# A change to a kernel

A Trainium2 kernel in raw Bass. Each change is traced through the code before it is run; then its result is given, and at the end why.

## The inputs

From the reference program:

~~~python
D_MODEL = 1024
BATCH = 1
SEQ = 256
DEPTH = 1
HEAD_DIM = 64
N_HEADS = D_MODEL // HEAD_DIM
N_HEADS_MOBA = N_HEADS // 2
N_HEADS_DIL = N_HEADS - N_HEADS_MOBA
MOBA_BLOCK = 256
MOBA_TOPK = 3
Q_BLOCK = 128
DILATED_BRANCHES = ((128, 1), (512, 4), (2048, 16))
D_FF = ((8 * D_MODEL // 3 + 255) // 256) * 256
ROPE_THETA = 10000.0
RMS_EPS = 1e-6
NEG_INF = -1e30
ATTN_SCALE = 1.0 / math.sqrt(HEAD_DIM)
kernel_name = "hybrid_moba_dilated_parallel_heads"
_drawn_inputs = setup_inputs
def setup_inputs(seed: int = 0) -> dict:
    key = jax.random.key(seed)
    ks = jax.random.split(key, 12)
    f32 = jnp.float32
    x = jax.random.normal(ks[0], (BATCH, SEQ, D_MODEL), f32)
    attn_norm = 1.0 + 0.02 * jax.random.normal(ks[1], (D_MODEL,), f32)
    w_in = jax.random.normal(ks[2], (D_MODEL, 3 * D_MODEL), f32) * D_MODEL ** -0.5
    moba_out_norm = 1.0 + 0.02 * jax.random.normal(ks[3], (N_HEADS_MOBA * HEAD_DIM,), f32)
    dil_out_norm = 1.0 + 0.02 * jax.random.normal(ks[4], (N_HEADS_DIL * HEAD_DIM,), f32)
    w_out = jax.random.normal(ks[5], (D_MODEL, D_MODEL), f32) * D_MODEL ** -0.5
    ffn_norm = 1.0 + 0.02 * jax.random.normal(ks[6], (D_MODEL,), f32)
    w_gate = jax.random.normal(ks[7], (D_MODEL, D_FF), f32) * D_MODEL ** -0.5
    w_up = jax.random.normal(ks[8], (D_MODEL, D_FF), f32) * D_MODEL ** -0.5
    w_down = jax.random.normal(ks[9], (D_FF, D_MODEL), f32) * D_FF ** -0.5
    final_norm = 1.0 + 0.02 * jax.random.normal(ks[10], (D_MODEL,), f32)
    return {"x": x, "attn_norm": attn_norm, "w_in": w_in,
            "moba_out_norm": moba_out_norm, "dil_out_norm": dil_out_norm,
            "w_out": w_out, "ffn_norm": ffn_norm, "w_gate": w_gate,
            "w_up": w_up, "w_down": w_down, "final_norm": final_norm}
def setup_inputs(seed=0):
    import zlib
    import numpy as np
    out = dict(_drawn_inputs(seed))
    spreads = {}
    factors = {'moba_out_norm': 5.565, 'dil_out_norm': 5.325, 'ffn_norm': 4.907, 'final_norm': 2.935}
    for name, (base, spread) in spreads.items():
        noise = np.random.default_rng([zlib.crc32(name.encode()), seed]).standard_normal(out[name].shape)
        drawn = base * np.exp(spread * noise) if base else spread * noise
        out[name] = __import__('jax').numpy.asarray(drawn.astype(out[name].dtype))
    for name, factor in factors.items():
        out[name] = (out[name] * factor).astype(out[name].dtype)
    return out
~~~

## The kernel

This version passes the check below. Parts that the changes do not touch are left out, as marked.

~~~python
import concourse.bass as bass
from concourse import mybir
from contextlib import ExitStack
SEQ, D_MODEL, HEAD_DIM, D_FF = 256, 1024, 64, 2816
EPS = 1e-6
MEAN_SCALE = D_MODEL ** -0.5
P = 128
SH = SEQ // P
KT = D_MODEL // P
NB = 512
GW = D_MODEL // 2
GH = GW // HEAD_DIM
HPAIRS = GH // 2
WARM = 8
SINGLES = KT
RING = 12
QUAD = 4
NQ = RING // QUAD
FC = 256
NCH = D_FF // FC
FT = FC // P
QKV_BLOCKS = 6 * KT
# ... lines 23 to 28 left out
FIRST_QUADS = 2
OUT_BLOCKS = KT * D_MODEL // NB
GU_BLOCKS = KT
DOWN_BLOCKS = FT * D_MODEL // NB
STEP_BLOCKS = GU_BLOCKS + DOWN_BLOCKS
FFN0 = QKV_BLOCKS + OUT_BLOCKS
STEP1 = FFN0 + GU_BLOCKS
# ... lines 36 to 53 stand in the diff
MASK_W = P + SEQ
C_END = C_MASK + 2 * MASK_W
G_ATTN, G_MIX, G_FFN, G_END = 0, KT, 2 * KT, 3 * KT
FRONT_W = 480
# ... lines 58 to 152 left out
def build(nc, x, first, weights, gains, final_norm, table, out):
# ... lines 154 to 156 left out
    with ctx:
        def sb(name, shape, dt=f32):
# ... lines 159 to 165 stand in the diff
        x_hi = sb("x_hi", [P, KT, SEQ], f32r)
# ... lines 167 to 174 stand in the diff
        rope_b = sb("rope_b", [P, GW])
# ... lines 176 to 190 stand in the diff
        rsum_squares = sb("rsum_squares", [P, 2 * SH, SQ])
        rsums = sb("rsums", [P, 2, SH, GH])
        gain = sb("gain", [P, G_END])
        warm_out = sb("warm_out", [P, 2])
# ... lines 195 to 198 left out
        rstd = sb("rstd", [P, 10])
# ... lines 200 to 203 left out
        turned_sums = nc.dram_tensor("turned_sums", (2 * SH, SQ, P), f32, kind="Internal")
        o_squares, o_halves = rot[:, 1, 0, :], rot[:, 1, 1, 0:SEQ]
# ... lines 206 to 212 stand in the diff
            first_dst.append(room[:, word:word + width])
            for k in row_blocks:
                first_x[k] = room[:, word:word + SEQ]
                word += SEQ
            for b in blocks:
# ... lines 218 to 227 stand in the diff
        in_x = [sem(f"in_x{s}") for s in range(SH)]
        x0_hi = sem("x0_hi")
# ... lines 230 to 237 left out
        hi_ready = sem("hi_ready")
        lo_ready = sem("lo_ready")
        hi_single = sem("hi_single")
        lo_single = sem("lo_single")
        blk_done = sem("blk_done")
        xt_pe = sem("xt_pe")
        xt_hi = sem("xt_hi")
        xt_lo = sem("xt_lo")
# ... lines 246 to 251 left out
        in_p = [sem(f"in_p{i}") for i in range(LANDINGS)]
# ... lines 253 to 256 left out
        scored = sem("scored")
        max_ready = sem("max_ready")
        exp_done = sem("exp_done")
        valued = sem("valued")
# ... lines 261 to 265 left out
        o_squared = sem("o_squared")
# ... lines 267 to 270 left out
        ot_lo = sem("ot_lo")
        sq_done = sem("sq_done")
        consts_ready = sem("consts_ready")
# ... lines 274 to 287 stand in the diff
        fin_ready = sem("fin_ready")
        fin_dve = sem("fin_dve")
# ... lines 290 to 296 left out
        def _(sp):
            def pair(q, pos, h):
                first = 2 * h
                sp.dma_start(raw[:, pos * QUAD + first:pos * QUAD + first + 2, :].rearrange("p b n -> p (b n)"),
                             weights[bass.ds(q - FIRST_QUADS, 1), :, first * NB:(first + 2) * NB]
                             .rearrange("q p n -> (q p) n")).then_inc(raw_full[2 * pos + h], 16)
# ... lines 303 to 315 left out
            for pos in range(1, NQ):
                for h in range(2):
                    sp.wait_ge(lo_ready, 2 * pos + h + 1)
                    pair(NQ + pos, pos, h)
            sp.dma_start(tab[:, C_MASK:C_END], table[:, C_MASK:C_END]).then_inc(in_mask, 16)
            def ring_quad(r, pos):
                for h in range(2):
# ... lines 323 to 335 stand in the diff
                             rsum_squares[:, n, :]).then_inc(out_sums[n], 16)
            def sums_back(n):
                sp.wait_ge(out_sums[n], 16)
                if n < SH:
                    sp.wait_ge(turned, 6)
                else:
                    sp.wait_ge(o_ready, n - 1)
# ... lines 343 to 345 left out
            def item(it):
                kind, n = it
                if kind == "place":
# ... lines 349 to 351 left out
                    for i in range(JS):
                        sp.dma_start(*place(n, i)).then_inc(in_p[n % LANDINGS], 16)
# ... lines 354 to 357 left out
            for r in range(2, HR):
                for pos in range(NQ):
# ... lines 360 to 379 stand in the diff
            sp.wait_ge(fin_dve, 2)
            sp.dma_start(out[0, P:2 * P, NB:2 * NB], normed[:, 1, 1, :]).then_inc(out_sent, 16)
# ... lines 382 to 389 stand in the diff
            def x_turn(j):
                dst = bank[4 + j]
                for a in range(2):
                    for s in range(SH):
                        kt = 2 * j + a
                        ins = pe.transpose(dst[:, a * SEQ + s * P:a * SEQ + (s + 1) * P],
                                           xs[:, s, kt * P:(kt + 1) * P], ident)
                ins.then_inc(xt_pe, 1)
            def item(it):
                kind = it[0]
                if kind == "turn":
                    _, g, qk_i, s = it
# ... lines 402 to 529 left out
            for i in range(QKV_BLOCKS, FFN0, QUAD):
                for h in range(SH * QUAD):
                    out_block(i + h % QUAD, h // QUAD)
# ... lines 533 to 601 stand in the diff
                        pe.wait_ge(lo_ready, FFN0 // 2 + k // 2 + 1)
# ... lines 603 to 609 stand in the diff
                    first_chunk(k, s)
                if k == 1:
                    item(("ffnturn", 2))
                    item(("ffnturn", 3))
# ... lines 614 to 624 stand in the diff
            act.wait_ge(warm_ready, 1)
            act.activation(warm_out[:, 0:1], warm[:, 0:1], ACT.Exp)
            def ring_loads(p):
                return 16 * (p // (RING // 2) + (0 if p % (RING // 2) < SINGLES // 2 else 1))
            def split_hi(slot, pos, loads, done):
                act.wait_ge(raw_full[pos], loads)
                if done is not None:
                    act.wait_ge(blk_done, done)
                act.activation(w_hi[:, slot:slot + 2, :], raw[:, slot:slot + 2, :], ACT.Copy).then_inc(hi_ready, 1)
# ... lines 634 to 636 left out
            def split_pair(p):
                split_hi(2 * p % RING, p % (RING // 2), ring_loads(p), 2 * p - 10 if p >= RING // 2 else None)
# ... lines 639 to 674 left out
            def item(it):
# ... lines 676 to 725 left out
                elif kind == "place":
# ... lines 727 to 730 left out
                    for i in range(JS):
                        act.dma_start(*place(T, i)).then_inc(in_p[T % LANDINGS], 16)
# ... lines 733 to 736 left out
            for i in range(FFN0):
                for it in ACT_PLAN.get(i, []):
# ... lines 739 to 786 stand in the diff
                sum_squares(xs[:, s, cols], cols.stop - cols.start, dst[:, 8 + s:9 + s], MEAN_SCALE)
            def finish(n):
                act.wait_ge(rstd_ready, rstd_count["final"])
                act.wait_ge(gained, n + 1)
                act.activation(normed[:, 0, n, :], normed[:, 0, n, :], ACT.Copy,
                               scale=rstd[:, 8:9]).then_inc(fin_ready, 1)
# ... lines 793 to 804 left out
        def _(dve):
            dve.memset(warm[:], 0.0).then_inc(warm_ready, 1)
            dve.memset(rsums[:], 1.0).then_inc(inverted, 1)
            def split_lo(slot, ready):
                dve.wait_ge(hi_ready, ready)
                dve.tensor_tensor(w_lo[:, slot:slot + 2, :], raw[:, slot:slot + 2, :],
                                  w_hi[:, slot:slot + 2, :].bitcast(f32), ALU.subtract).then_inc(lo_ready, 1)
            def split_pair(p):
                split_lo(2 * p % RING, p + 1)
# ... lines 814 to 859 left out
            def item(it):
# ... lines 861 to 934 left out
                elif kind == "residual":
                    g, n = it[1] // 2, it[1] % 2
                    dve.wait_ge(blk_done, QKV_BLOCKS + 8 * g + 4 * n + 4)
                    for s in range(SH):
# ... lines 939 to 941 left out
                        cols = xs[:, s, n * NB:(n + 1) * NB]
                        dve.scalar_tensor_tensor(cols, bank[2 * n + s][:], rstd[:, 2 + 2 * g + s:3 + 2 * g + s], cols,
                                                 ALU.mult, ALU.add).then_inc(res_done, 1)
                elif kind == "ffnturn":
                    ffn_turn(it[1])
            for i in range(FFN0):
                for it in DVE_PLAN.get(i, []):
# ... lines 949 to 1005 stand in the diff
                dve.tensor_tensor(xs[:, s, at], src[:, cols], xs[:, s, at], ALU.add).then_inc(res_done, 1)
            def with_gain(s, n, cols, done):
                at = slice(n * NB + cols.start, n * NB + cols.stop)
                dve.wait_ge(res_done, done)
# ... lines 1010 to 1028 stand in the diff
            dve.tensor_tensor_reduce(out=normed[:, 1, 1, right], in0=last, in1=last, scale=1.0 / D_MODEL,
                                     scalar=ms[:, 0:1], op0=ALU.mult, op1=ALU.add,
                                     accum_out=ms[:, 1:2]).then_inc(ms_end, 1)
            dve.wait_ge(rstd_ready, rstd_count["final"] + 1)
            dve.scalar_tensor_tensor(normed[:, 1, 1, right], last, rstd[:, 9:10], gain_out[:, NB + NH:2 * NB],
                                     ALU.mult, ALU.mult).then_inc(fin_dve, 1)
# ... lines 1035 to 1038 left out
        def _(pool):
# ... lines 1040 to 1060 left out
            def add_squares(n):
# ... lines 1062 to 1065 left out
                pool.tensor_tensor(o_sums[:, n % 2, :], o_halves[:, 0:P], o_halves[:, P:SEQ],
                                   ALU.add).then_inc(o_added, 1)
            def inverse_rms_of_o(g):
                c = slice(2 + 2 * g, 4 + 2 * g)
                pool.wait_ge(o_msq, g + 1)
                pool.tensor_tensor(rstd[:, c], msq[:, c], neg_half[:, c], ALU.pow).then_inc(rstd_ready, 1)
            for g in range(2):
                add_squares(2 * g)
# ... lines 1074 to 1079 stand in the diff
def kernel(**inputs):
    import numpy as np
# ... lines 1082 to 1107 left out
    get = {n: np.ascontiguousarray(a) for n, a in inputs.items()}
    def quads(w):
        return [np.concatenate(list(w[i:i + QUAD]), axis=1) for i in range(0, len(w), QUAD)]
# ... lines 1111 to 1120 left out
    def gate_up(c):
        cols = np.arange(c * FC, (c + 1) * FC)
        if c < NCH - 1:
# ... lines 1124 to 1131 stand in the diff
    loads += down(NCH - 1)
    x = get["x"]
    x_turned = x[0].T.reshape(KT, P, SEQ)
    first = np.concatenate([np.concatenate([x_turned[k] for k in row_blocks] + [qkv[b] for b in blocks], axis=1).reshape(-1)
# ... lines 1136 to 1147 left out
~~~

## The check

Each version is built for the chip and then run in the instruction-level simulator with its race detector on. The run must end, and the outputs must be finite and agree with the reference within bounds. A version can fail by a data race, a semaphore race, a deadlock, NaN or inf, wrong values, a read of memory that it has not written, or a refusal by the build. The simulator fills memory that was never written with NaN and refuses most reads of bytes that still belong to an earlier tile. The race detector takes semaphore waits and drains, with what follows from them, as order. Queue order serves between TensorE's matmuls and transposes, except in the row-tile case below; on another engine it does not order a compute instruction's write after an earlier compute instruction's read, whatever the distance. It also counts as data races, when nothing orders them, two engines on one PSUM bank and 32-partition quadrant, reads included; two matmuls from different row tiles of one tiling mode into one bank and quadrant; and two Pool instructions in which different Q7 cores both read or both write the same 16 partitions, the cores being counted from each operand's start partition. A wait on an engine's compute instruction covers its earlier compute instructions. Most reads of SBUF or PSUM bytes last written under another tensor's name are refused, padding included.

## Change 1, to the kernel above

~~~diff
--- before.py
+++ after.py
@@ -36,18 +36,28 @@
 LAG_HI, LAG_LO = 2, 4
 BLOCKS = FFN0 + NCH * STEP_BLOCKS
 PAIRS = BLOCKS // 2
-HR = (STEP1 + STEP_BLOCKS) // RING
-HI0, LO0 = (STEP1 + RING - LAG_HI) // 2, (STEP1 + RING - LAG_LO) // 2
+G_PAIRS = GU_BLOCKS // 2
+STEP1_PAIR = STEP1 // 2
+HR = STEP1 // RING
 EARLY_HI = (RING + QUAD) // 2
 TURN_BANK = (4, 5), (4, 6)
 VALUE_BANK = 7, 6
 SCORE_BANKS = (4, 5), (4, 5), (6, 7)
 NH = NB // 2
 SC_TILES = 6
+RAW_B12, RAW_B11, RAW_B21, RAW_B22, RAW_P, RAW_Q, RAW_R, RAW_S = range(8)
+H_A11, H_A22, H_A12, H_G, H_E, H_F, H_H = range(7)
+X_A21, X_A11, X_A22, X_A12 = range(4)
+FORMS_A, FORMS_B = range(RAW_B11, RAW_P + 1), range(RAW_Q, RAW_S + 1)
+PRODUCTS = {1: (H_A11, RAW_B11), 2: (H_A12, RAW_B21), 3: (H_H, RAW_B22), 4: (H_A22, RAW_S),
+            5: (H_E, RAW_P), 6: (H_F, RAW_R), 7: (H_G, RAW_Q)}
+PRODUCT_BANK = {1: 0, 2: 1, 5: 2, 3: 3, 7: 6, 6: 7, 4: 5}
+GU_BANK = 4
 COLUMNS = (0, 0), (0, 1), (1, 0), (1, 1), (0, 2), (1, 2)
 QKV_AT = {gw: n for n, gw in enumerate(COLUMNS)}
 SQUARES, LANDINGS = 3, 6
 ROOM = (LANDINGS + SQUARES) * NB + 2 * D_MODEL
+DRAW = ROOM - 8 * NB
 SQ = 32
 JS = P // SQ
 C_ID, C_KEYS, C_ROPE, C_MASK = 0, P, 2 * P, 2 * P + 2 * SH * HEAD_DIM
@@ -159,7 +169,7 @@
             return ctx.enter_context(nc.sbuf_tensor(name, shape, dt))
         def sem(name):
             return ctx.enter_context(nc.semaphore(name))
-        sb("front", [P, FRONT_W])
+        front = sb("front", [P, FRONT_W])
         raw = sb("raw", [P, RING, NB])
         w_hi = sb("w_hi", [P, RING, NB], f32r)
         w_lo = sb("w_lo", [P, RING, NB], f32r)
@@ -167,8 +177,8 @@
         x_lo = sb("x_lo", [P, KT, SEQ], f32r)
         o_hi = sb("o_hi", [P, KT, SEQ], f32r)
         o_lo = sb("o_lo", [P, KT, SEQ], f32r)
-        h_hi = sb("h_hi", [P, FT * SH, P], f32r)
-        h_lo = sb("h_lo", [P, FT * SH, P], f32r)
+        h_hi = sb("h_hi", [P, 2, 8, P], f32r)
+        h_lo = sb("h_lo", [P, 2, 8, P], f32r)
         xs = sb("xs", [P, SH, D_MODEL])
         rot = sb("rot", [P, 2, SH, GW])
         rope_a = sb("rope_a", [P, GW])
@@ -176,15 +186,15 @@
         vals = sb("vals", [P, 2, SH, GW])
         qkT_hi = sb("qkT_hi", [P, 2, HPAIRS, SEQ], f32r)
         qkT_lo = sb("qkT_lo", [P, 2, HPAIRS, SEQ], f32r)
-        qkT_first = sb("qkT_first", [P, 2, HPAIRS, P])
+        qkT_first = vals[:, 1, :, :].rearrange("p a (h s) -> p a h s", h=HPAIRS)
         probs = sb("probs", [P, 4, NB])
         room = sb("room", [P, ROOM])
         landed = room[:, 0:LANDINGS * NB].rearrange("p (l i c) -> p l i c", l=LANDINGS, i=JS)
         p_squares = room[:, LANDINGS * NB:ROOM - 2 * SH * GW].rearrange("p (l i c) -> p l i c", l=SQUARES, i=JS)
         o_sb = room[:, ROOM - 2 * SH * GW:ROOM].rearrange("p (g s d) -> p g s d", g=2, s=SH)
-        junk = sb("junk", [P, D_MODEL], bf16)
+        junk = probs[:, 0, :].bitcast(bf16)
         warm = sb("warm", [P, NB], bf16)
-        rotary = sb("rotary", [P, SH, 2 * HEAD_DIM])
+        rotary = front[:, 0:SH * 2 * HEAD_DIM].rearrange("p (s d) -> p s d", s=SH)
         tab = sb("tab", [P, C_END])
         neg_max = sb("neg_max", [P, 2, SH, GH])
         sums = sb("sums", [P, 2, SH, GH])
@@ -206,7 +216,21 @@
         o_sums = rot[:, 1, 1, SEQ:GW].rearrange("p (s t) -> p s t", s=SH)
         hid, silu = rope_a[:].rearrange("p (s f) -> p s f", s=SH), rope_b[:].rearrange("p (s f) -> p s f", s=SH)
         gain_out = vals[:, 0, :, :].rearrange("p s d -> p (s d)")
-        squares, h_turned = p_squares[:, 0, :, :], landed[:, 0, :, :]
+        h_turned, squares = landed[:, 0, :, :], landed[:, 1, :, :]
+        h_sums = room[:, 2 * NB:3 * NB].rearrange("p (x i b) -> p x i b", x=4, b=SQ)
+        up = room[:, 3 * NB:4 * NB].rearrange("p (s f) -> p s f", s=SH)
+        part_p1, part_u, part_w, part_v = probs[:, 1, :], probs[:, 2, :], probs[:, 3, :], room[:, 4 * NB:5 * NB]
+        down_raw = room[:, DRAW:ROOM].rearrange("p (b n) -> p b n", n=NB)
+        down_hi = o_hi[:].rearrange("p a s -> p (a s)").rearrange("p (b n) -> p b n", n=NB)
+        down_lo = o_lo[:].rearrange("p a s -> p (a s)").rearrange("p (b n) -> p b n", n=NB)
+        more_hi = qkT_hi[:].rearrange("p a h s -> p (a h s)").rearrange("p (b n) -> p b n", n=NB)
+        more_lo = qkT_lo[:].rearrange("p a h s -> p (a h s)").rearrange("p (b n) -> p b n", n=NB)
+        def gate_up_at(c, k, n):
+            if c % 2 == 0:
+                return tuple(w[:, QUAD + k:QUAD + k + n, :] for w in (w_hi, w_lo))
+            if k < QUAD:
+                return tuple(w[:, k:k + n, :] for w in (w_hi, w_lo))
+            return tuple(w[:, k - QUAD:k - QUAD + n, :] for w in (more_hi, more_lo))
         first_dst, first_x, first_w, word = [], {}, {}, 0
         for row_blocks, blocks in FIRST_LOADS:
             width = len(row_blocks) * SEQ + len(blocks) * NB
@@ -218,10 +242,8 @@
                 first_w[b] = room[:, word:word + NB]
                 word += NB
         bank = [ctx.enter_context(nc.psum_tensor(f"bank{i}", [P, NB], f32)) for i in range(8)]
-        hidden = [h[:].rearrange("p x (i b) -> p x i b", b=SQ) for h in (h_hi, h_lo)]
         placed = h_turned.rearrange("p i (x b) -> p x i b", b=SQ)
-        turned_out = squares.rearrange("p j (t s b) -> p (j t) s b", t=FT, s=SH)
-        hidden_last = (o_hi[:, 0:FT, :].rearrange("p a s -> p (a s)"), o_lo[:, 0:FT, :].rearrange("p a s -> p (a s)"))
+        turned_out = squares.rearrange("p j (t s b) -> p s (j t) b", t=FT, s=SH)
         ident = tab[:, C_ID:C_ID + P]
         ident_ja = tab[:, C_KEYS:C_KEYS + P]
         raw_full = [sem(f"raw_full{i}") for i in range(RING // 2)]
@@ -274,14 +296,26 @@
         msq_step = sem("msq_step")
         rstd_ready = sem("rstd_ready")
         res_done = sem("res_done")
-        gu_half = sem("gu_half")
-        silu_done = sem("silu_done")
+        gu_done = sem("gu_done")
+        evacuated = sem("evacuated")
         hid_ready = sem("hid_ready")
         hid_turned = sem("hid_turned")
         in_h = sem("in_h")
         ht_pe = sem("ht_pe")
         ht_hi = sem("ht_hi")
         ht_lo = sem("ht_lo")
+        h_sum = sem("h_sum")
+        last_hi = sem("last_hi")
+        last_lo = sem("last_lo")
+        in_down = sem("in_down")
+        w_sum = sem("w_sum")
+        down_hi_ready = sem("down_hi_ready")
+        down_lo_ready = sem("down_lo_ready")
+        down_done = sem("down_done")
+        part_done = sem("part_done")
+        p1_copied = sem("p1_copied")
+        combined = sem("combined")
+        combined_pool = sem("combined_pool")
         end_done = sem("end_done")
         ms_end = sem("ms_end")
         gained = sem("gained")
@@ -323,13 +357,27 @@
                     sp.wait_ge(lo_ready, r * (RING // 2) + (2 * pos + h + 1 - RING // 2))
                     pair(r * NQ + pos, pos, h)
             def place_squares(c):
-                sp.wait_ge(hid_turned, c * SH + SH)
-                if isinstance(c, int) and c == 0:
+                sp.wait_ge(hid_turned, c + 1)
+                if c == 0:
                     sp.wait_ge(valued, SC_TILES)
                 else:
-                    sp.wait_ge(ht_lo, c)
+                    sp.wait_ge(ht_lo, 2 * c - 1)
                 for i in range(JS):
                     sp.dma_start(h_turned[:, i, :], squares[i * SQ:(i + 1) * SQ, :, :]).then_inc(in_h, 16)
+            def gate_up_pair(c, j):
+                sp.wait_ge(lo_ready, STEP1_PAIR + (c - 2) * G_PAIRS + j + 1 if c > 1 else STEP1_PAIR - RING // 2 + j + 1)
+                pair((STEP1 + (c - 1) * STEP_BLOCKS) // QUAD + j // 2, j // 2, j % 2)
+            def down_blocks(c):
+                if c == 0:
+                    sp.wait_ge(valued, SC_TILES)
+                    sp.wait_ge(ot_lo, 2 * SH)
+                    sp.wait_ge(o_squared, 2 * SH)
+                else:
+                    sp.wait_ge(down_lo_ready, 2 * c - 1)
+                    sp.wait_ge(w_sum, 3 * c)
+                q = (STEP1 + c * STEP_BLOCKS + GU_BLOCKS) // QUAD
+                sp.dma_start(down_raw[:, 0:QUAD, :].rearrange("p b n -> p (b n)"),
+                             weights[q - FIRST_QUADS, :, :]).then_inc(in_down, 16)
             def sums_out(n):
                 sp.wait_ge(rsum_ready, n + 1)
                 sp.dma_start(turned_sums[n, :, :].rearrange("c (i a) -> i c a", a=SQ),
@@ -360,20 +408,26 @@
                     ring_quad(r, pos)
                     for it in PLACE.get((r, pos), ()):
                         item(it)
-            ring_quad(HR, 0)
-            ring_quad(HR, 1)
-            place_squares(0)
-            ring_quad(HR, 2)
-            with sp.Fori(1, BLOCKS // RING - HR) as c:
-                ring_quad(c + HR, 0)
-                place_squares(c)
-                ring_quad(c + HR, 1)
-                ring_quad(c + HR, 2)
-            for q in range(BLOCKS // RING * NQ, BLOCKS // QUAD):
-                for h in range(2):
-                    sp.wait_ge(lo_ready, 2 * q + h - 5)
-                    pair(q, q % NQ, h)
-            place_squares(NCH - 2)
+            for j in range(G_PAIRS):
+                gate_up_pair(1, j)
+            down_blocks(0)
+            for j in range(G_PAIRS):
+                gate_up_pair(2, j)
+            for h in range(2):
+                sp.wait_ge(lo_ready, STEP1_PAIR - 2 + h + 1)
+                pair(BLOCKS // QUAD - 1, 2, h)
+            def step(c):
+                place_squares(c - 1)
+                if c + 2 < NCH:
+                    gate_up_pair(c + 2, 0)
+                    gate_up_pair(c + 2, 1)
+                    gate_up_pair(c + 2, 2)
+                if c < NCH - 1:
+                    down_blocks(c)
+                if c + 2 < NCH:
+                    gate_up_pair(c + 2, 3)
+            for c in range(1, NCH):
+                step(c)
             for n in range(2):
                 sp.wait_ge(fin_ready, n + 1)
                 sp.dma_start(out[0, 0:P, n * NB:(n + 1) * NB], normed[:, 0, n, :]).then_inc(out_sent, 16)
@@ -382,8 +436,9 @@
             sp.wait_ge(out_sent, 16 * 2 * SH)
         @block.tensor
         def _(pe):
-            def three_pass(dst, a_hi, a_lo, slot, first, last, cols=slice(0, NB)):
-                w1, w2 = w_hi[:, slot, cols], w_lo[:, slot, cols]
+            def three_pass(dst, a_hi, a_lo, slot, first, last):
+                return three_products(dst, a_hi, a_lo, w_hi[:, slot, :], w_lo[:, slot, :], first, last)
+            def three_products(dst, a_hi, a_lo, w1, w2, first, last):
                 pe.matmul(dst, a_hi, w1, start=first, stop=False)
                 pe.matmul(dst, a_hi, w2, start=False, stop=False)
                 return pe.matmul(dst, a_lo, w1, start=False, stop=last)
@@ -533,69 +588,81 @@
                     if h % 2:
                         for it in PE_PLAN.get(i + h // 2, []):
                             item(it)
-            def gate_up(k, s, slot):
+            def gate_up(c, k, s):
                 cols = slice(s * P, (s + 1) * P)
-                ins = three_pass(bank[4 + s][:], x_hi[:, k, cols], x_lo[:, k, cols], slot, k == 0, k == KT - 1)
-                if s == SH - 1:
-                    ins.then_inc(blk_done, 1)
-                elif k == KT - 1:
-                    ins.then_inc(gu_half, 1)
+                w1, w2 = gate_up_at(c, k, 1)
+                dst = bank[GU_BANK + s if c < 2 else GU_BANK]
+                ins = three_products(dst[:], x_hi[:, k, cols], x_lo[:, k, cols], w1[:, 0, :], w2[:, 0, :],
+                                     k == 0, k == KT - 1)
+                if k == KT - 1:
+                    ins.then_inc(gu_done, 1)
+            def gate_up_half(c, s, h):
+                for k in range(QUAD * h, QUAD * h + QUAD):
+                    if s == 0 and k % 2 == 0:
+                        pe.wait_ge(lo_ready, STEP1_PAIR + (c - 1) * G_PAIRS + k // 2 + 1)
+                    gate_up(c, k, s)
+            def product(c, n, w1, w2):
+                h, _ = PRODUCTS[n]
+                return three_products(bank[PRODUCT_BANK[n]][:], h_hi[:, c % 2, h, :], h_lo[:, c % 2, h, :], w1, w2,
+                                      c == 0, c == NCH - 2 and n not in (2, 3, 4))
+            def down_first(c, order=(1, 2, 5, 3)):
+                pe.wait_ge(down_lo_ready, 2 * c + 1)
+                pe.wait_ge(ht_lo, 2 * c + 2)
+                for n in order:
+                    at = PRODUCTS[n][1] - FORMS_A[0]
+                    ins = product(c, n, down_hi[:, at, :], down_lo[:, at, :])
+                ins.then_inc(down_done, 1)
+            def down_second(c, order=(7, 6, 4)):
+                pe.wait_ge(down_lo_ready, 2 * c + 2)
+                for n in order:
+                    if c == 0 and n == 4:
+                        pe.wait_ge(evacuated, 4)
+                    at = PRODUCTS[n][1] - FORMS_B[0]
+                    ins = product(c, n, down_hi[:, at, :], down_lo[:, at, :])
+                ins.then_inc(down_done, 1)
             def turn_last_hidden():
-                pe.wait_ge(hid_ready, NCH * 2)
-                pe.wait_ge(xt_lo, 2 * KT)
+                pe.wait_ge(hid_ready, NCH)
+                pe.wait_ge(evacuated, 2 * NCH)
                 for t in range(FT):
                     for s in range(SH):
-                        ins = pe.transpose(bank[6][:, (t * SH + s) * P:(t * SH + s + 1) * P],
+                        ins = pe.transpose(bank[GU_BANK][:, (t * SH + s) * P:(t * SH + s + 1) * P],
                                            hid[:, s, t * P:(t + 1) * P], ident)
                 ins.then_inc(ht_pe, 1)
-            end_parts = [o[:, 0:FT, :].rearrange("p a (s b) -> p (a s) b", b=P) for o in (o_hi, o_lo)]
-            def down_part(parts, t, n, s, slot, first, last):
-                return three_pass(bank[2 * n + s][:], parts[0][:, t * SH + s, :], parts[1][:, t * SH + s, :],
-                                  slot + 2 * t + n, first, last)
-            def down(c, pair0, slot0, first):
+            def last_downs():
+                c = NCH - 2
+                pe.wait_ge(down_lo_ready, 2 * c + 2)
+                pe.wait_ge(ht_lo, 2 * c + 2)
+                for n in (6, 7):
+                    at = PRODUCTS[n][1] - FORMS_B[0]
+                    product(c, n, more_hi[:, at, :], more_lo[:, at, :]).then_inc(part_done, 1)
+                for n in (1, 5):
+                    at = PRODUCTS[n][1] - FORMS_A[0]
+                    product(c, n, down_hi[:, at, :], down_lo[:, at, :]).then_inc(part_done, 1)
+                turn_last_hidden()
+                for n in (2, 3):
+                    at = PRODUCTS[n][1] - FORMS_A[0]
+                    product(c, n, down_hi[:, at, :], down_lo[:, at, :])
+                at = PRODUCTS[4][1] - FORMS_B[0]
+                product(c, 4, more_hi[:, at, :], more_lo[:, at, :])
+                pe.wait_ge(lo_ready, STEP1_PAIR + (NCH - 1) * G_PAIRS + 2)
+                pe.wait_ge(last_lo, 1)
+                def plain(dst, t, s, n, cols, first, last):
+                    x = t * SH + s
+                    return three_products(dst[:, cols], h_hi[:, 0, x, :], h_lo[:, 0, x, :],
+                                          w_hi[:, 2 * t + n, cols], w_lo[:, 2 * t + n, cols], first, last)
+                whole = slice(0, NB)
+                for s, n, to in ((0, 0, PRODUCT_BANK[4]), (0, 1, GU_BANK), (1, 0, PRODUCT_BANK[2])):
+                    for t in range(FT):
+                        ins = plain(bank[to], t, s, n, whole, to == GU_BANK and t == 0, t == FT - 1)
+                    ins.then_inc(end_done, 1)
                 for t in range(FT):
-                    pe.wait_ge(lo_ready, pair0 + (t + 1))
-                    if t == 0:
-                        pe.wait_ge(ht_lo, c + 1)
-                    for n in range(2):
-                        for s in range(SH):
-                            ins = down_part((h_hi, h_lo), t, n, s, slot0, first and t == 0, False)
-                        ins.then_inc(blk_done, 1)
-            def last_downs():
-                old, new = (h_hi, h_lo), end_parts
-                pe.wait_ge(lo_ready, PAIRS - 2)
-                pe.wait_ge(ht_lo, NCH - 1)
-                for t, n, s in ((0, 0, 0), (0, 0, 1), (0, 1, 0)):
-                    down_part(old, t, n, s, GU_BLOCKS, False, False)
-                turn_last_hidden()
-                for t, n, s in ((1, 0, 0), (1, 1, 0), (1, 0, 1)):
-                    down_part(old, t, n, s, GU_BLOCKS, False, False)
-                pe.wait_ge(lo_ready, PAIRS)
-                pe.wait_ge(ht_lo, NCH)
-                for s, n in ((0, 0), (0, 1), (1, 0)):
-                    for t in range(FT):
-                        ins = down_part(new, t, n, s, 0, False, t == FT - 1)
-                    ins.then_inc(end_done, 1)
-                for cols, dst in ((slice(0, NH), bank[3]), (slice(NH, NB), bank[7])):
-                    for i, (parts, t) in enumerate((p, t) for p in (old, new) for t in range(FT)):
-                        slot = (GU_BLOCKS if parts is old else 0) + 2 * t + 1
-                        ins = three_pass(dst[:, cols], parts[0][:, t * SH + 1, :], parts[1][:, t * SH + 1, :], slot,
-                                         dst is bank[7] and i == 0, i == 2 * FT - 1, cols)
-                    ins.then_inc(end_done, 1)
-            def step(c, first=False, last=False):
-                pair0 = c * (STEP_BLOCKS // 2) + (STEP1 - STEP_BLOCKS) // 2
-                for h in range(2):
-                    for s in range(SH):
-                        if h == 0:
-                            pe.wait_ge(hid_ready, c * 2 + (s - 1))
-                        for k in range(QUAD * h, QUAD * h + QUAD):
-                            if s == 0 and k % 2 == 0:
-                                pe.wait_ge(lo_ready, pair0 + (k // 2 + 1))
-                            gate_up(k, s, k)
-                if last:
-                    last_downs()
-                else:
-                    down(c - 1, pair0 + GU_BLOCKS // 2, GU_BLOCKS, first)
+                    ins = plain(bank[PRODUCT_BANK[3]], t, 1, 1, slice(0, NH), False, t == FT - 1)
+                ins.then_inc(end_done, 1)
+                pe.wait_ge(p1_copied, 1)
+                pe.wait_ge(combined, 5)
+                for t in range(FT):
+                    ins = plain(bank[PRODUCT_BANK[1]], t, 1, 1, slice(NH, NB), t == 0, t == FT - 1)
+                ins.then_inc(end_done, 1)
             def first_chunk(k, s):
                 if s == 0:
                     if k % 2 == 0:
@@ -603,7 +670,7 @@
                     pe.wait_ge(xt_lo, KT + k + 1)
                 if k == 0 and s == 1:
                     pe.wait_ge(xt_lo, KT + 4)
-                gate_up(k, s, (FFN0 + k) % RING)
+                gate_up(0, k, s)
             pe.wait_ge(xt_lo, KT + 2)
             for k in range(QUAD):
                 for s in range(SH):
@@ -614,11 +681,27 @@
             for s in range(SH):
                 for k in range(QUAD, KT):
                     first_chunk(k, s)
+            for h in range(2):
+                for s in range(SH):
+                    if h == 0:
+                        pe.wait_ge(evacuated, s + 1)
+                    gate_up_half(1, s, h)
             pe.wait_ge(res_done, 8)
-            step(1, first=True)
-            with pe.Fori(2, NCH - 1) as c:
+            down_first(0)
+            def step(c):
+                pe.wait_ge(evacuated, 2 * c if c > 2 else 3)
+                for h in range(2):
+                    gate_up_half(c, 0, h)
+                down_second(c - 2)
+                pe.wait_ge(evacuated, 2 * c + 1)
+                for h in range(2):
+                    gate_up_half(c, 1, h)
+                if c < NCH - 1:
+                    down_first(c - 1)
+                else:
+                    last_downs()
+            for c in range(2, NCH):
                 step(c)
-            step(NCH - 1, last=True)
         @block.scalar
         def _(act):
             act.dma_start(gain[:], gains[:, :]).then_inc(in_gain, 16)
@@ -739,48 +822,92 @@
                     item(it)
                 if i % 2 and (i - 1 + RING - LAG_HI) // 2 >= EARLY_HI:
                     split_pair((i - 1 + RING - LAG_HI) // 2)
-            def gated(c, done, first, halves=range(SH)):
-                if first:
+            def gate_up_hi(c, j):
+                p = STEP1_PAIR + (c - 1) * G_PAIRS + j
+                act.wait_ge(raw_full[j], ring_loads(STEP1_PAIR + j) + 16 * (c - 1))
+                if c == 1:
+                    act.wait_ge(scored, SC_TILES)
+                else:
+                    act.wait_ge(gu_done, 2 * c - 2)
+                act.activation(gate_up_at(c, 2 * j, 2)[0], raw[:, 2 * j:2 * j + 2, :], ACT.Copy).then_inc(hi_ready, 1)
+            def evacuate(c, s):
+                if c == 0 and s == 0:
                     act.wait_ge(rstd_ready, rstd_count["ffn"])
-                for s in halves:
-                    act.wait_ge(*((blk_done, done) if s else (gu_half, c + 1)))
-                    if not first:
-                        act.wait_ge(hid_ready, c * 2 + (s - 1))
-                    act.activation(silu[:, s, :], bank[4 + s][:, 0:FC], ACT.Silu,
-                                   scale=rstd[:, 6 + s:7 + s]).then_inc(silu_done, 1)
+                    act.wait_ge(valued, SC_TILES)
+                act.wait_ge(gu_done, 2 * c + s + 1)
+                if c and s == 0:
+                    act.wait_ge(hid_ready, c)
+                src = bank[GU_BANK + s if c < 2 else GU_BANK]
+                act.activation(silu[:, s, :], src[:, 0:FC], ACT.Silu, scale=rstd[:, 6 + s:7 + s])
+                act.activation(up[:, s, :], src[:, FC:2 * FC], ACT.Copy,
+                               scale=rstd[:, 6 + s:7 + s]).then_inc(evacuated, 1)
             def hidden_hi(c):
-                act.wait_ge(in_h, c * 16 * JS + 16 * JS)
-                act.activation(hidden[0], placed, ACT.Copy).then_inc(ht_hi, 1)
+                act.wait_ge(in_h, (c + 1) * 16 * JS)
+                if c >= 2:
+                    act.wait_ge(down_done, 2 * c - 2)
+                act.activation(h_hi[:, c % 2, H_A11:H_A12 + 1, :].rearrange("p x (i b) -> p x i b", b=SQ),
+                               placed[:, X_A11:X_A12 + 1, :, :], ACT.Copy).then_inc(ht_hi, 1)
+            def hidden_sums_hi(c):
+                act.wait_ge(h_sum, 3 * c + 3)
+                act.activation(h_hi[:, c % 2, H_G:H_H + 1, :].rearrange("p x (i b) -> p x i b", b=SQ),
+                               h_sums, ACT.Copy).then_inc(ht_hi, 1)
+            def down_first_hi(c):
+                act.wait_ge(w_sum, 3 * c + 1)
+                act.wait_ge(*((down_done, 2 * c) if c else (blk_done, FFN0)))
+                act.activation(down_hi, down_raw[:, FORMS_A[0]:FORMS_A[-1] + 1, :], ACT.Copy).then_inc(down_hi_ready, 1)
+            def down_second_hi(c):
+                act.wait_ge(w_sum, 3 * c + 3)
+                if c < NCH - 2:
+                    act.wait_ge(down_done, 2 * c + 1)
+                    to = down_hi
+                else:
+                    act.wait_ge(gu_done, 2 * c + 2)
+                    to = more_hi
+                act.activation(to[:, 0:len(FORMS_B), :], down_raw[:, FORMS_B[0]:FORMS_B[-1] + 1, :],
+                               ACT.Copy).then_inc(down_hi_ready, 1)
+            def last_down_hi(j):
+                act.wait_ge(raw_full[G_PAIRS + j], ring_loads(FFN0 // 2 + 2 + j) + 16)
+                act.wait_ge(gu_done, 2 * NCH - 2)
+                act.activation(w_hi[:, 2 * j:2 * j + 2, :], raw[:, 8 + 2 * j:10 + 2 * j, :], ACT.Copy).then_inc(hi_ready, 1)
             def last_hidden_hi():
                 act.wait_ge(ht_pe, 1)
-                act.activation(hidden_last[0], bank[6][:], ACT.Copy).then_inc(ht_hi, 1)
-            split_pair(37)
+                act.activation(h_hi[:, 0, 0:FT * SH, :].rearrange("p x b -> p (x b)"), bank[GU_BANK][:],
+                               ACT.Copy).then_inc(last_hi, 1)
+            gate_up_hi(1, 1)
             item(("ffnturn", 2))
             item(("ffnturn", 3))
             residual_squares(1)
             act.activation(warm_out[:, 1:2], warm[:, 0:1], ACT.Silu)
-            split_pair(38)
-            split_pair(39)
-            gated(0, STEP1, True, [0])
-            split_pair(40)
-            gated(0, STEP1, True, [1])
+            gate_up_hi(1, 2)
+            gate_up_hi(1, 3)
+            evacuate(0, 0)
+            evacuate(0, 1)
             act.dma_start(gain_out, final_norm.partition_broadcast(P)).then_inc(in_gout, 16)
-            def step(c, pairs):
-                def split(m):
-                    if m < pairs:
-                        p = HI0 + m
-                        split_hi(2 * p % RING, p % (RING // 2), c * 16 + (ring_loads(p) - 16),
-                                 c * STEP_BLOCKS + (2 * (HI0 + m) - 10 - STEP_BLOCKS))
-                split(0)
+            def step(c):
+                if c > 1:
+                    down_second_hi(c - 2)
+                if c < NCH - 1:
+                    gate_up_hi(c + 1, 0)
+                    gate_up_hi(c + 1, 1)
                 hidden_hi(c - 1)
-                for m in range(1, 4):
-                    split(m)
-                gated(c, c * STEP_BLOCKS + (STEP1 - STEP_BLOCKS + GU_BLOCKS), False)
-                split(4)
-                split(5)
-            with act.Fori(1, NCH - 1) as c:
-                step(c, 6)
-            step(NCH - 1, PAIRS - HI0 - (NCH - 2) * STEP_BLOCKS // 2)
+                hidden_sums_hi(c - 1)
+                if c == 1:
+                    down_first_hi(0)
+                evacuate(c, 0)
+                if c > 1:
+                    down_first_hi(c - 1)
+                if c < NCH - 1:
+                    gate_up_hi(c + 1, 2)
+                    gate_up_hi(c + 1, 3)
+                else:
+                    down_second_hi(c - 1)
+                    last_down_hi(0)
+                    last_down_hi(1)
+                evacuate(c, 1)
+            for c in range(1, NCH):
+                step(c)
+            act.wait_ge(part_done, 3)
+            act.activation(part_p1, bank[PRODUCT_BANK[1]][:], ACT.Copy).then_inc(p1_copied, 1)
             last_hidden_hi()
             def end_squares(s, cols, dst, done):
                 act.wait_ge(res_done, done)
@@ -949,57 +1076,111 @@
                     item(it)
                 if i % 2 and (i - 1 + RING - LAG_LO) // 2 >= SINGLES // 2:
                     split_pair((i - 1 + RING - LAG_LO) // 2)
-            def multiply(c, halves=range(SH), first=False):
-                for s in halves:
-                    dve.wait_ge(silu_done, c * 2 + (s + 1))
-                    if not first:
-                        dve.wait_ge(hid_turned, c * 2 + (s - 1))
-                    dve.scalar_tensor_tensor(hid[:, s, :], bank[4 + s][:, FC:2 * FC], rstd[:, 6 + s:7 + s],
-                                             silu[:, s, :], ALU.mult, ALU.mult).then_inc(hid_ready, 1)
-            def turn_squares(c, first=False):
-                for s in range(SH):
-                    dve.wait_ge(hid_ready, c * 2 + (s + 1))
-                    if s == 0:
-                        if first:
-                            for T in range(2 * SC_TILES - SQUARES, 2 * SC_TILES):
-                                dve.wait_ge(in_p[T % LANDINGS], (T // LANDINGS + 1) * 16 * JS)
-                        else:
-                            dve.wait_ge(in_h, c * 16 * JS)
-                    dve.transpose(turned_out[:, :, s, :], hid[:, s, :].rearrange("p (x a) -> p x a", a=SQ)
-                                  ).then_inc(hid_turned, 1)
+            def gate_up_lo(c, j):
+                dve.wait_ge(hi_ready, STEP1_PAIR + (c - 1) * G_PAIRS + j + 1)
+                hi, lo = gate_up_at(c, 2 * j, 2)
+                dve.tensor_tensor(lo, raw[:, 2 * j:2 * j + 2, :], hi.bitcast(f32), ALU.subtract).then_inc(lo_ready, 1)
+            def multiply(c):
+                dve.wait_ge(evacuated, 2 * c + 2)
+                dve.tensor_tensor(hid, up, silu, ALU.mult).then_inc(hid_ready, 1)
+            def turn_squares(c):
+                dve.wait_ge(hid_ready, c + 1)
+                if c == 0:
+                    dve.wait_ge(valued, SC_TILES)
+                else:
+                    dve.wait_ge(in_h, c * 16 * JS)
+                dve.transpose(turned_out, hid.rearrange("p s (x a) -> p s x a", a=SQ)).then_inc(hid_turned, 1)
+            def hidden_sums(c):
+                dve.wait_ge(in_h, (c + 1) * 16 * JS)
+                dve.tensor_tensor(h_sums[:, 0:2, :, :], placed[:, X_A21, :, :].unsqueeze(1).to_broadcast([P, 2, JS, SQ]),
+                                  placed[:, X_A11:X_A22 + 1, :, :], ALU.subtract).then_inc(h_sum, 1)
+                dve.wait_ge(h_sum, 3 * c + 1)
+                dve.tensor_tensor(h_sums[:, H_F - H_G, :, :], placed[:, X_A11, :, :], h_sums[:, H_E - H_G, :, :],
+                                  ALU.subtract).then_inc(h_sum, 1)
+                dve.wait_ge(h_sum, 3 * c + 2)
+                dve.tensor_tensor(h_sums[:, H_H - H_G, :, :], placed[:, X_A12, :, :], h_sums[:, H_F - H_G, :, :],
+                                  ALU.subtract).then_inc(h_sum, 1)
             def hidden_lo(c):
-                dve.wait_ge(ht_hi, c + 1)
-                dve.tensor_tensor(hidden[1], placed, hidden[0].bitcast(f32), ALU.subtract).then_inc(ht_lo, 1)
+                dve.wait_ge(ht_hi, 2 * c + 1)
+                for x, n, src in ((H_A11, 3, placed[:, X_A11:X_A12 + 1, :, :]), (H_G, 4, h_sums)):
+                    if x:
+                        dve.wait_ge(ht_hi, 2 * c + 2)
+                    hi, lo = (h[:, c % 2, x:x + n, :].rearrange("p x (i b) -> p x i b", b=SQ) for h in (h_hi, h_lo))
+                    dve.tensor_tensor(lo, src, hi.bitcast(f32), ALU.subtract).then_inc(ht_lo, 1)
+            def down_sums(c):
+                dve.wait_ge(in_down, 16 * c + 16)
+                dve.tensor_tensor(down_raw[:, RAW_P:RAW_Q + 1, :], down_raw[:, RAW_B11:RAW_B22 + 1:2, :],
+                                  down_raw[:, RAW_B12, :].unsqueeze(1).to_broadcast([P, 2, NB]), ALU.add).then_inc(w_sum, 1)
+                dve.wait_ge(w_sum, 3 * c + 1)
+                dve.tensor_tensor(down_raw[:, RAW_R, :], down_raw[:, RAW_P, :], down_raw[:, RAW_B22, :],
+                                  ALU.add).then_inc(w_sum, 1)
+                dve.wait_ge(w_sum, 3 * c + 2)
+                dve.tensor_tensor(down_raw[:, RAW_S, :], down_raw[:, RAW_R, :], down_raw[:, RAW_B21, :],
+                                  ALU.add).then_inc(w_sum, 1)
+            def down_first_lo(c):
+                dve.wait_ge(down_hi_ready, 2 * c + 1)
+                dve.tensor_tensor(down_lo, down_raw[:, FORMS_A[0]:FORMS_A[-1] + 1, :], down_hi.bitcast(f32),
+                                  ALU.subtract).then_inc(down_lo_ready, 1)
+            def down_second_lo(c):
+                dve.wait_ge(down_hi_ready, 2 * c + 2)
+                hi, lo = (down_hi, down_lo) if c < NCH - 2 else (more_hi, more_lo)
+                dve.tensor_tensor(lo[:, 0:len(FORMS_B), :], down_raw[:, FORMS_B[0]:FORMS_B[-1] + 1, :],
+                                  hi[:, 0:len(FORMS_B), :].bitcast(f32), ALU.subtract).then_inc(down_lo_ready, 1)
+            def last_down_lo(j):
+                dve.wait_ge(hi_ready, STEP1_PAIR + (NCH - 1) * G_PAIRS + j + 1)
+                at = slice(2 * j, 2 * j + 2)
+                dve.tensor_tensor(w_lo[:, at, :], raw[:, 8 + 2 * j:10 + 2 * j, :], w_hi[:, at, :].bitcast(f32),
+                                  ALU.subtract).then_inc(lo_ready, 1)
             def last_hidden_lo():
-                dve.wait_ge(ht_hi, NCH)
-                dve.tensor_tensor(hidden_last[1], bank[6][:], hidden_last[0].bitcast(f32),
-                                  ALU.subtract).then_inc(ht_lo, 1)
-            split_pair(36)
+                dve.wait_ge(last_hi, 1)
+                hi, lo = (h[:, 0, 0:FT * SH, :].rearrange("p x b -> p (x b)") for h in (h_hi, h_lo))
+                dve.tensor_tensor(lo, bank[GU_BANK][:], hi.bitcast(f32), ALU.subtract).then_inc(last_lo, 1)
+            gate_up_lo(1, 0)
             item(("ffnturn", 2))
             item(("ffnturn", 3))
-            split_pair(37)
-            split_pair(38)
-            multiply(0, [0], first=True)
-            split_pair(39)
-            multiply(0, [1], first=True)
-            turn_squares(0, first=True)
-            def step(c, pairs, last=False):
-                def split(m):
-                    if m < pairs:
-                        split_lo(2 * (LO0 + m) % RING, c * (STEP_BLOCKS // 2) + (LO0 + m + 1 - STEP_BLOCKS // 2))
-                split(0)
+            gate_up_lo(1, 1)
+            gate_up_lo(1, 2)
+            gate_up_lo(1, 3)
+            multiply(0)
+            turn_squares(0)
+            def step(c):
+                if c > 1:
+                    down_second_lo(c - 2)
+                if c < NCH - 1:
+                    gate_up_lo(c + 1, 0)
+                    gate_up_lo(c + 1, 1)
+                hidden_sums(c - 1)
+                down_sums(c - 1)
                 hidden_lo(c - 1)
-                for m in range(1, 4):
-                    split(m)
+                if c < NCH - 1:
+                    gate_up_lo(c + 1, 2)
+                down_first_lo(c - 1)
+                if c < NCH - 1:
+                    gate_up_lo(c + 1, 3)
+                else:
+                    down_second_lo(c - 1)
+                    last_down_lo(0)
+                    last_down_lo(1)
                 multiply(c)
-                if not last:
+                if c < NCH - 1:
                     turn_squares(c)
-                split(4)
-                split(5)
-            with dve.Fori(1, NCH - 1) as c:
-                step(c, 6)
-            step(NCH - 1, PAIRS - LO0 - (NCH - 2) * STEP_BLOCKS // 2, last=True)
+            for c in range(1, NCH):
+                step(c)
+            p1, p5, p6, p7 = (bank[PRODUCT_BANK[n]][:] for n in (1, 5, 6, 7))
+            c11, c22 = xs[:, 1, 0:NB], xs[:, 0, NB:2 * NB]
+            dve.wait_ge(part_done, 2)
+            dve.tensor_tensor(c22, p7, c22, ALU.add).then_inc(combined, 1)
+            dve.wait_ge(p1_copied, 1)
+            dve.tensor_tensor(part_u, p6, part_p1, ALU.subtract).then_inc(combined, 1)
+            dve.wait_ge(combined, 2)
+            dve.tensor_tensor(part_w, p7, part_u, ALU.add).then_inc(combined, 1)
             last_hidden_lo()
+            dve.wait_ge(part_done, 4)
+            dve.tensor_tensor(part_v, p5, part_u, ALU.add).then_inc(combined, 1)
+            dve.tensor_tensor(c11, p1, c11, ALU.add).then_inc(combined, 1)
+            dve.wait_ge(combined, 4)
+            dve.tensor_tensor(c22, c22, part_v, ALU.add).then_inc(combined, 1)
+            dve.wait_ge(combined, 6)
             def add_end(s, n, cols, done, src):
                 at = slice(n * NB + cols.start, n * NB + cols.stop)
                 dve.wait_ge(end_done, done)
@@ -1010,19 +1191,21 @@
                 dve.tensor_tensor(normed[:, s, n, cols], xs[:, s, at], gain_out[:, at], ALU.mult).then_inc(gained, 1)
             full, left, right = slice(0, NB), slice(0, NH), slice(NH, NB)
             dve.wait_ge(in_gout, 16)
-            add_end(0, 0, full, 1, bank[0])
+            dve.wait_ge(combined_pool, 1)
+            add_end(0, 0, full, 1, bank[PRODUCT_BANK[4]])
             with_gain(0, 0, full, 9)
-            add_end(0, 1, full, 2, bank[2])
+            add_end(0, 1, full, 2, bank[GU_BANK])
             with_gain(0, 1, full, 10)
-            add_end(1, 0, full, 3, bank[1])
+            add_end(1, 0, full, 3, bank[PRODUCT_BANK[2]])
             with_gain(1, 0, full, 11)
-            add_end(1, 1, left, 4, bank[3])
-            add_end(1, 1, right, 4, bank[3])
+            dve.wait_ge(combined_pool, 2)
+            add_end(1, 1, left, 4, bank[PRODUCT_BANK[3]])
+            add_end(1, 1, right, 4, bank[PRODUCT_BANK[3]])
             with_gain(1, 1, left, 12)
             dve.wait_ge(sq_done, 10)
             dve.tensor_scalar(ms[:, 0:1], ssq[:, 9:10], ssq2[:, 9:10], EPS, ALU.add, ALU.add).then_inc(ms_end, 1)
             dve.wait_ge(res_done, 13)
-            add_end(1, 1, right, 5, bank[7])
+            add_end(1, 1, right, 5, bank[PRODUCT_BANK[1]])
             last = xs[:, 1, NB + NH:2 * NB]
             dve.wait_ge(res_done, 14)
             dve.wait_ge(ms_end, 1)
@@ -1074,6 +1257,11 @@
                 add_squares(2 * g + 1)
                 inverse_rms_of_o(g)
             inverse_rms_of_parts((6, 8), 4, 6)
+            c21, c12 = xs[:, 0, 0:NB], xs[:, 1, NB:2 * NB]
+            pool.wait_ge(combined, 3)
+            pool.tensor_tensor(c21, c21, part_w, ALU.subtract).then_inc(combined_pool, 1)
+            pool.wait_ge(combined, 4)
+            pool.tensor_tensor(c12, c12, part_v, ALU.add).then_inc(combined_pool, 1)
             inverse_rms_of_parts((8, 9), 7, 8)
             pool.wait_ge(ms_end, 2)
             pool.tensor_tensor(rstd[:, 9:10], ms[:, 1:2], neg_half[:, 9:10], ALU.pow).then_inc(rstd_ready, 1)
@@ -1124,8 +1312,8 @@
             cols = cols.reshape(FT, SQ, JS).transpose(2, 0, 1).reshape(-1)
         return quads(np.concatenate([get["w_gate"][:, cols], get["w_up"][:, cols]], axis=1).reshape(KT, P, NB))
     def down(c):
-        w = get["w_down"][c * FC:(c + 1) * FC].reshape(FT, P, 2, NB).transpose(0, 2, 1, 3)
-        return quads(w.reshape(FT * 2, P, NB))
+        w = get["w_down"][c * FC:(c + 1) * FC].reshape(FT, P, 2, NB).transpose(0, 2, 1, 3).reshape(FT * 2, P, NB)
+        return quads(w[[1, 0, 2, 3]] if c < NCH - 1 else w)
     loads += gate_up(0)
     for c in range(1, NCH):
         loads += gate_up(c) + down(c - 1)
~~~

### Trace

1. The hunks in diff order.
- Constants: `HR = STEP1 // RING` = 6; raw, H and X form indices; `PRODUCT_BANK`; `GU_BANK` 4; `DRAW` = 6656-4096 = 2560.
- Tensors: h_hi/h_lo become [P,2,8,P]. `qkT_first` becomes a view of vals[:,1], `junk` of probs[:,0], `rotary` of front.
- Views: squares, h_sums, up, part_v and down_raw in room; down_hi/lo in o_hi/o_lo; more_hi/lo in qkT; `gate_up_at`.
- Semaphores: gu_done, evacuated, h_sum, w_sum, in_down and others are added.
- SP: unrolled loads and `down_blocks`.
- PE: seven products per chunk and a new tail.
- ACT and DVE: separate gate/up splits, evacuation, sums, hi/lo forms, combination.
- Pool: a subtract and an add into xs.
- Host: `w[[1, 0, 2, 3]]` for all but the last chunk.

2. Is the algebra right? `placed` has x = t*2+s, so A21=(s0,t0), A11=(s1,t0), A22=(s0,t1), A12=(s1,t1). Host order gives B12,B11,B21,B22. G=A21-A11, E=A21-A22, F=A11-E, H=A12-F; P=B11+B12, Q=B22+B12, R=P+B22, S=R+B21.
With U=p6-p1, V=p5+U, W=p7+U: p3+V = A12B22+F(R-B22)+EP-A11B11 = A12B22+A11B12. p4-W uses F+G=A22 and R=Q+B11 and gives A22B21+A21B11. p7+V gives A21B12+A22B22. c11 takes p1+p2. The xs slices (c11 = s1 n0, c22 = s0 n1, c21 = s0 n0, c12 = s1 n1) agree. The values close.

3. Last chunk's plain products: s0 n0 accumulates in bank 5 (p4), s0 n1 starts in bank 4, s1 n0 goes to bank 1 (p2), s1 n1 left to bank 3 and right to bank 0 with a start. `add_end` reads bank 3 for both halves, then bank 0's right half. All parts are added once.

4. Weight indices. FFN0=64, STEP1=72, BLOCKS=196. Chunk 1 is quad 18, down(0) is block 80 = quad 20, last down quad 48; the host order agrees. raw_full: `ring_loads(36+j)`=96 for chunk 1, +16 per later chunk, one load each. The last down uses `ring_loads(34+j)`+16 = 112 on raw_full[4..5], whose sixth load was pair 34/35. Counts match.

5. Weight slots. Even chunks use slots 4..11, odd ones 0..3 and qkT. `gu_done, 2 * c - 2` covers chunk c-2 on both halves, as gate_up increments at k=7. Chunk 0 is at 4+k, equal to (64+k)%12. Pair 36 is split in ACT's loop: at i=63, (62+10)//2=36; DVE's loop ends at 35, and `gate_up_lo(1, 0)` follows.

6. For chunk 1, does `act.wait_ge(scored, SC_TILES)` replace enough? Pairs 2 and 3 write qkT, whose last PE reads are scores: closed. Pair 1 writes w_hi slots 2,3, which held out-projection blocks 62,63. Pair 37 used to wait blk_done 2*37-10 = 64; now ACT's last printed such wait is 62, from pair 36. raw_full[1] gives only lo_ready 32. ACT's in-loop ffnturn items 0 and 1 would order it if PE turns them after block 63, since waiting a PE instruction covers earlier ones. PE_PLAN, ACT_PLAN and those items are left out, so this stays open.

7. PSUM. Chunks 0,1 use banks 4,5. Step c waits `evacuated` 3 for c=2 (chunk 1, s=0), 6 for c=3 (chunk 2 complete), 20 for c=10; its second half waits 2c+1. p4's first write to bank 5 waits evacuated 4. down_first(0) into 0..3 follows res_done 8, the two-by-two-by-two residuals. Banks 6,7 follow xt_lo 16. Silu needs no increment: the following Copy's increment covers it.

8. Hidden route, chunk 0: evacuated 2, multiply, hid_ready 1, transpose after valued 6, hid_turned 1, four DMAs, in_h 64. Chunk c's DMA waits ht_lo 2c-1, the first lo of chunk c-1, after ACT's hi and DVE's sums in `placed`.
Does DVE's next write of h_sums follow its second hidden_lo read? `turn_squares(c)` waits hid_ready c+1, DVE's own later multiply, covering that read. hid's rewrite in multiply(c) follows in_h, hence hid_turned. silu/up rewrites wait hid_ready c. h_hi[c%2] waits down_done 2c-2, the second products of c-2. These close.

9. Down forms. The load into down_raw[0:4] waits down_lo_ready 2c-1 and w_sum 3c; all readers of blocks 0..3 precede those. Forms 4..7 are rewritten after down_second_lo of the previous chunk: its ACT read is covered by down_hi_ready, its DVE read by the h_sum self-waits in hidden_sums. down_hi first forms wait down_done 2c (blk_done 64 for c=0), second forms 2c+1; at c=9 they go to more_hi after gu_done 20. The first load overlays landed[5] and p_squares after valued 6; the forms overlay o_sb, behind ot_lo 4 and o_squared 4. ot_lo's increments are left out.

10. Is there a waiting cycle? Middle trip c=5. ACT: second_hi(3) needs first products of 3 (PE step 4); pairs 0,1 of chunk 6 were loaded in SP step 4; hidden_hi(4) needs SP step 5, whose hid_turned 5 came at the end of DVE step 4; evacuate(5,0) needs PE half 0, whose splits DVE finished in step 4; first_hi(4) needs down_done 8, which PE gives after second_lo(3). DVE does that first in step 5. Last trip: DVE's last_down_lo follows ACT's, all before evacuate(10,1), which waits gu_done 22 from PE after evacuated 21. No cycle.

11. Tail. `combined` counts c22 1, U 2, W 3, V 4, c11 5, c22 6. PE's overwrite of bank 0 waits p1_copied and combined 5, so both readers are done. Bank 4: ACT reads after ht_pe, DVE after last_hi, PE writes after last_lo. Pool reads W after 3, V after 4, touches only SBUF; DVE waits combined_pool 1 and 2 before adding to c21 and c12. h buffer 0 was last read for chunk 8, before turn_last_hidden in PE's order.

12. New aliases. rotary needs 256 of front's 480 words. junk is 1024 bf16 = 512 fp32 in probs[:,0]; end combinations use probs 1..3. qkT_first is 2*4*128 words, exactly vals[:,1]; value columns are last in COLUMNS, but those accesses are left out. Net space is +12288-4096-2048-1024 = +5120 bytes; the total cannot be formed.

13. Operand shapes: the transpose output is s step 32, (j t) step 64, b step 1: three free dimensions, mergeable since 128 = 2*64. The broadcast and stepped slice 1:4:2 are ordinary. Each DVE add has at most one PSUM input, as the Trainium skill's PSUM page requires.

14. Weighing: algebra, counts, bank ownership and waits close on the printed lines. The riskiest new access is w_hi slots 2,3 in `gate_up_hi(1, 1)`; no printed line closes it. An ordered ffnturn would protect it; without that, a data race would come first. The vals alias is next. No printed line shows a definite fault, so a pass is more likely than not.

Verdict before the run: it passes the check (chance of passing: 66 in 100).

### Result

The version failed with a data race.

~~~text
RaceCondition: Single-core race (core 0)
WRITE(w_hi) without proper synchronization with prior op READ(w_hi) which is PE instruction #545, but this WRITE is only synchronized with PE instructions through #542.
Prior Instruction I-1036 :  PE Matmult out=[dt.float32@bank3_set:[[512, 128], [1, 512]]] in=[dt.float32r@w_hi_set+1024:[[6144, 128], [1, 512]], dt.float32r@o_lo_set+1664:[[2048, 128], [1, 128]]] start_tensor_calc=False stop_tensor_calc=False tile_size=(128, 128) tile_position=(0, 0)  update:S[blk_done]++1
Current Instruction I-2220 : ACT Activation wait:S[scored]>=6 out=[dt.float32r@w_hi_set+1024:[[6144, 128], [1, 1024]]] in=[dt.float32@raw_set+1024:[[6144, 128], [1, 1024]], 0, 1, 0] func=ActivationFunctionType.Copy  update:S[hi_ready]++1
~~~

## Trying a fix

Step 6 of the trace found it: `gate_up_hi(1, 1)` overwrites slots 2 and 3, offset 1024, after only `scored` 6. PE #545 is block 62's last read of slot 2; #542 is `blk_done` 62. Block 63 needs `blk_done` 64, so the repair waits for `FFN0`.

~~~diff
--- before.py
+++ after.py
@@ -828,4 +828,5 @@
                 if c == 1:
                     act.wait_ge(scored, SC_TILES)
+                    act.wait_ge(blk_done, FFN0)
                 else:
                     act.wait_ge(gu_done, 2 * c - 2)
~~~

`FFN0` is 64, which PE reaches at block 63 without needing pair 37, and the old `split_pair(37)` waited for the same count, so no cycle appears. The `w_lo` rewrite follows through `hi_ready`. Pair 36 already waits for 62, enough for slots 0 and 1. No space is added. The remaining risk is a hidden fault in the new aliases of `probs`, `vals` and `room`, or in the long tail; their printed waits close. Chance of passing: 77 in 100.

The patched version passed the check.

The run confirms that waiting for `FFN0` closes the reported overwrite and that no further fault shows in the check; the patched version was not run on a chip. This cures the fault. Pairs 38 and 39, which write qkT, repeat the wait, but `gate_up_hi(1, 1)` already stands before them on ACT, so they give up nothing more. One wait just before that call would serve too.

## Why change 1 failed

The deciding rule comes from the check: a write after another engine's read must be ordered after that read, by semaphore waits or drains and what follows from them. Before the change `split_pair(37)` supplied it through its `blk_done` argument. A chip could be harmed: the Trainium skill's architecture page says that engines run in parallel and calls unsynced access to the same memory a real hazard. How often the overwrite would win was not measured.

The trace in hindsight. Step 6 found the exact place, then left it open on the chance that ACT's "ffnturn items 0 and 1" supplied the order. Step 14 turned that into a likely pass and wrote that "No printed line shows a definite fault", although the lost wait was in view.

The chance could be weighed but not settled, since `PE_PLAN` is left out; the message shows that no such turn supplied the order. `dve.wait_ge(blk_done, QKV_BLOCKS + 8 * g + 4 * n + 4)` gives 60 for g = 1, n = 0 and 64 for n = 1. If the ffn turns number their columns as `x_turn` does, turns 0 and 1 cover columns 0 to 511, the n = 0 half, so their data likely needs only 60. On ACT `item(("ffnturn", 2))` and `residual_squares(1)` come after `gate_up_hi(1, 1)` and cannot protect it. The new `down_first_hi(0)`, with `(blk_done, FFN0)`, also showed which count ends the out-projection.

To carry over. When a change replaces a buffer's release wait, name the last reader of every slot the write covers and check that the write is still ordered after that reader, by the new wait or by another before it; if the reader is a compute instruction, a wait may count a later compute instruction of its engine, since it covers the earlier compute instructions. A wait that frees another buffer of the same helper, as `scored` may for qkT, need not free `w_hi`.
